# A change to a kernel

A Trainium2 kernel in raw Bass. Each change is traced through the code before it is run; then its result is given, and at the end why.

## The inputs

From the reference program:

~~~python
D_MODEL = 1024
BATCH = 1
SEQ = 256
DEPTH = 1
CHUNK = 64
D_RNN = 1024
RNN_BLOCKS = 16
RNN_BLOCK_DIM = D_RNN // RNN_BLOCKS
CONV_WIDTH = 4
LRU_C = 8.0
N_HEADS = 16
N_KV_HEADS = 4
HEAD_DIM = 64
D_ATTN = N_HEADS * HEAD_DIM
D_KV = N_KV_HEADS * HEAD_DIM
IDX_HEADS = 8
IDX_DIM = 64
TOPK_MAX = 256
D_FF = 4 * D_MODEL
N_BRANCHES = 2
EPS = 1e-6
SPLITS = (D_RNN, D_RNN, D_ATTN, D_KV, D_KV, IDX_HEADS * IDX_DIM, IDX_DIM, IDX_HEADS, N_BRANCHES * D_MODEL)
D_IN = D_RNN + D_RNN + D_ATTN + D_KV + D_KV + IDX_HEADS * IDX_DIM + IDX_DIM + IDX_HEADS + N_BRANCHES * D_MODEL
ATTN_HEADS = 4
QK_DIM = 64
V_DIM = 2 * QK_DIM
ATTN_WIDTH = ATTN_HEADS * V_DIM
ROPE_DIM = QK_DIM // 4
ROPE_THETA = 500000.0
Q_BLOCK = 128
HYENA_WIDTH = D_MODEL // 2
HYENA_ORDER = 2
FILTER_BANDS = 16
FILTER_EMB = 2 * FILTER_BANDS + 1
FILTER_HIDDEN = 64
DECAY_TARGET = 1e-2
FAST_DECAY_PCT = 0.3
SLOW_DECAY_PCT = 1.5
Q_COLS = ATTN_HEADS * 2 * QK_DIM
K_COLS = ATTN_HEADS * 2 * QK_DIM
def setup_inputs(seed=0):
    out = dict(first_inputs(seed))
    for name, value in second_inputs(seed + 1).items():
        if name != "x":
            out[name + "_2"] = value
    return out
def setup_inputs(seed=0):
    import zlib
    import numpy as np
    out = dict(_drawn_inputs(seed))
    spreads = {}
    factors = {'norm1_w': 2.788,
     'rg_ba': 8.0,
     'rg_bx': 8.0,
     'q_norm_w': 8.0,
     'k_norm_w': 8.0,
     'idx_k_norm_w': 3.891,
     'gate_b': 8.0,
     'norm2_w': 2.713,
     'norm1_g_2': 6.416,
     'short_conv_b_2': 8.0,
     'q_norm_g_2': 35.842,
     'k_norm_g_2': 42.098,
     'lambda_q1_2': 64.0,
     'lambda_k1_2': 32.542,
     'lambda_q2_2': 6.429,
     'lambda_k2_2': 200.0,
     'subln_g_2': 58.568,
     'filt_w1_2': 3.664,
     'filt_b1_2': 8.0,
     'filt_w2_2': 3.409,
     'filt_b2_2': 8.0,
     'filt_w3_2': 3.402,
     'filt_b3_2': 8.0,
     'filt_w_out_2': 3.257,
     'filt_freq_2': 8.0,
     'norm2_g_2': 23.841}
    for name, (base, spread) in spreads.items():
        noise = np.random.default_rng([zlib.crc32(name.encode()), seed]).standard_normal(out[name].shape)
        drawn = base * np.exp(spread * noise) if base else spread * noise
        out[name] = __import__('jax').numpy.asarray(drawn.astype(out[name].dtype))
    for name, factor in factors.items():
        out[name] = (out[name] * factor).astype(out[name].dtype)
    return out
~~~

## The kernel

This version passes the check below. Parts that the changes do not touch are left out, as marked.

~~~python
import math
from contextlib import ExitStack
import numpy as np
import concourse.bass as bass
from concourse import mybir
F32 = mybir.dt.float32
F32R = mybir.dt.float32r
ALU = mybir.AluOpType
ACT = mybir.ActivationFunctionType
AX = mybir.AxisListType
P = 128
T = 256
TT = T // P
D = 1024
KD = D // P
KV_HEADS, DH = 4, 64
# ... lines 17 to 24 left out
GROUP = P // CAP
# ... lines 26 to 29 left out
PIECE = 4
PIECES = 4
# ... lines 32 to 36 left out
VEC, _at = {}, 0
for _n, _w in (("norm1", 8), ("conv_w", 32), ("conv_b", 8), ("ba", 8), ("bx", 8), ("lam", 8), ("gate_b", 16),
               ("norm2", 8), ("norm1_2", 8), ("norm2_2", 8)):
    VEC[_n] = _at
    _at += _w
ROWS_A = _at
for _n, _w in (("sconv_w", 36), ("sconv_b", 12), ("qn", 1), ("kn", 1), ("ikn", 1), ("qn2", 1), ("kn2", 1),
               ("subln", 1), ("fb1", 1), ("fb2", 1), ("fb3", 1), ("freq", 1)):
    VEC[_n] = _at
    _at += _w
ROWS_B = _at - ROWS_A
# ... lines 48 to 93 left out
def two_layers(nc, I, table, cols, out):
    with ExitStack() as ctx:
        sems = {}
        def S(name):
            if name not in sems:
                sems[name] = ctx.enter_context(nc.semaphore(name.replace(" ", "_")))
            return sems[name]
# ... lines 101 to 105 left out
        vec = sb("vec", [P, ROWS_A + ROWS_B])
        with nc.sbuf_tensor("xh_parts", [P, 2 * KD, T], F32R) as xh_parts:
            pass
        xh = sb("xh", [P, 2 * KD, T])
        xT, hT = xh[:, 0:KD, :], xh[:, KD:2 * KD, :]
        with nc.sbuf_tensor("parts", [P, 8192], F32R) as parts:
            pass
        parts_room = sb("parts_room", [P, 8192])
        h_part = [parts[:, i * KD * T:(i + 1) * KD * T].rearrange("p (k t) -> p k t", k=KD) for i in range(2)]
        w_part = [parts[:, 4096 + i * 2048:6144 + i * 2048].rearrange("p (b k c) -> p b k c", b=PIECES, k=PIECE)
                  for i in range(2)]
        with nc.sbuf_tensor("tail_parts", [P, 2048], F32R) as tail_parts:
            pass
        tail = sb("tail", [P, 2048])
        sqr = tail[:, 0:1024].rearrange("p (i c) -> p i c", i=2)
# ... lines 121 to 126 left out
        with nc.sbuf_tensor("hidden_parts", [P, 24064], F32R) as hidden_parts:
# ... lines 128 to 131 left out
        arena = sb("arena", [P, 24064])
# ... lines 133 to 137 left out
        def V(name, k=0):
            return vec[:, VEC[name] + k:VEC[name] + k + 1]
# ... lines 140 to 147 left out
        def area_r(at, *shape):
            return hidden_parts[:, at:at + int(np.prod(shape))].rearrange("p (a b) -> p a b", b=shape[1])
# ... lines 150 to 152 left out
        def pair(v):
            return v.rearrange("p (a b) -> p a b", a=2)
# ... lines 155 to 188 left out
        xc = area(2080, 8, T)
        ra = area(4128, 8, T)
        ri = area(6176, 8, T)
# ... lines 192 to 197 stand in the diff
        iqT = area(14880, 4, T)
        ikpad = area(15904, 2, T)
# ... lines 200 to 211 left out
        gates_r = area(17440, 8, T)
        gates_a = area(14880, 8, T)
# ... lines 214 to 275 left out
        L2 = len(units)
# ... lines 277 to 283 left out
        RUN = 4
# ... lines 285 to 347 left out
        seq = {"bank": 0, "dense": 0}
        def done(job):
# ... lines 350 to 355 stand in the diff
        first_piece = {nh: HALF_PIECES * s for s, nh in enumerate(split_halves)}
        FF_PIECES = HALF_PIECES * len(split_halves)
# ... lines 358 to 371 left out
        def _(pe):
# ... lines 373 to 378 left out
            def wait_taken(job):
                b, n = bank_of[job]
                pe.wait_ge(emptied[b], n)
            def mm(o, l, r, first=True, last=True):
                return nc.tensor.matmul(o, lhsT=l, rhs=r, start=first, stop=last)
# ... lines 384 to 389 left out
            def dense_done(ins, job):
# ... lines 391 to 393 left out
                ins.then_inc(S("dense"), 1)
            def dense(n, h, src, nk=8):
                if h == 0:
                    slot_ready(n)
                w = slot_view(n, nk)
                ps = dense_bank((n, h))
                for t in range(2):
                    for k in range(nk):
# ... lines 402 to 408 stand in the diff
                        p = first_piece[(n, h)] + 2 * t + q
                        pe.wait_ge(S("pieces split"), p + 1)
                        for k in range(PIECE):
                            kk = PIECE * q + k
# ... lines 413 to 419 stand in the diff
                used_at[n] = ("pieces split", p + 1)
            def branch_split(n, h, src, counts, between=None):
                for i in range(2):
                    ps = take(4 + 2 * h + i, (n, 2 * h + i)) if n == L2 + 10 else dense_bank((n, 2 * h + i))
                    for t in range(2):
                        p = first_piece[(n, h)] + 2 * i + t
                        pe.wait_ge(S(split_at(p)[0]), split_at(p)[1])
                        for k in range(PIECE):
                            if h == 0 and i == 0 and t == 0:
                                pe.wait_ge(S("branch split"), counts[k])
# ... lines 430 to 437 left out
            def mixing_split(j):
                n, h = L2 + 12 + j // 2, j % 2
                ps = take((turn + j % 3) % 4, (n, h))
                for q in range(KD // PIECE):
                    for t in range(2):
                        p = first_piece[(n, h)] + 2 * q + t
                        pe.wait_ge(S(split_at(p)[0]), split_at(p)[1])
                        for k in range(PIECE):
                            kk = PIECE * q + k
                            if j == 0 and t == 0:
                                pe.wait_ge(S("branch split"), 6 + kk // 2)
# ... lines 449 to 456 left out
            def token_split(n, h_set, between):
                pss = [dense_bank((n, t)) for t in range(TT)]
                for k in range(KD):
                    p = first_piece[(n, 0)] + k
                    pe.wait_ge(S("pieces split"), p + 1)
                    pe.wait_ge(S("h split"), KD * h_set + k + 1)
                    for t in range(TT):
                        for m, (a, b) in enumerate(((0, 0), (0, 1), (1, 0))):
                            last = mm(pss[t][:, :], h_part[a][:, k, t * P:t * P + P],
                                      w_part[b][:, p % PIECES].rearrange("p k c -> p (k c)"),
                                      k == 0 and m == 0, k == KD - 1 and m == 2)
                    last.then_inc(S("pieces used"), 1)
                    if k == 3:
                        between()
                for t in range(TT):
                    dense_at[(n, t)] = ("pieces used", p + 1)
                used_at[n] = ("pieces split", p + 1)
# ... lines 474 to 635 left out
            halves = [(n, h) for n in range(6, 12) for h in range(2)]
# ... lines 637 to 645 left out
            for k in range(KD):
# ... lines 647 to 649 left out
                ps = take(4 + k % 4, ("rg", k))
                mm(ps[:, 0:T], wa[:, k, :], xc[:, k, :])
# ... lines 652 to 660 stand in the diff
                        ps = take(4 + 2 * jt + d, ("filter out", o, jt, d))
                        c = o * 1024 + d * 512
                        mm(ps[:, :], hid3[0:64, jt * P:jt * P + P], fwo[0:64, c:c + 512]).then_inc(S("filter out"), 1)
            def spectrum(o):
                pe.wait_ge(S("filter halves"), 2 * (o + 1))
# ... lines 666 to 668 left out
                    if jt:
                        last.then_inc(S("spectrum"), 1)
# ... lines 671 to 687 stand in the diff
                    pe.wait_ge(emptied[j], i + ub[j])
                    for t in range(2):
                        for q in range(KD // PIECE):
                            p = 4 * j + 2 * t + q
                            pe.wait_ge(S("pieces split"), i * 16 + (FF_PIECES + p + 1))
# ... lines 693 to 699 stand in the diff
                            last.then_inc(S("pieces used"), 1)
            for b in range(4):
                use[b] += 4
            ps = take(5, ("stats", 1))
            pe.wait_ge(S("squares of x summed"), 3)
            mm(ps[:, 0:T], mean_d, xsq2[:, 0, :]).then_inc(S("norm stats"), 1)
            ub = at["ff out"] = list(use)
            with pe.Fori(0, 4, 1) as i:
                for c in range(2):
                    pe.wait_ge(emptied[c], i + ub[c])
                    for q in range(UNIT_PIECES):
                        p = UNIT_PIECES * c + q
                        pe.wait_ge(S("pieces split"), i * 16 + (FF_PIECES + FF_IN_PIECES + p + 1))
                        pe.wait_ge(S("hidden split"), 2 * (q + 1))
                        for k in range(PIECE):
                            kk = PIECE * q + k
# ... lines 716 to 718 left out
                            if kk < 31:
                                last = mm(bank[c][:, 0:T], w_part[1][:, p % PIECES, k, :], f_part[0][:, kk, :], False, False)
                        last.then_inc(S("pieces used"), 1)
            for b in range(2):
                use[b] += 4
            norm_stats(2, hT, "squares", [k + 1 for k in range(KD)])
# ... lines 725 to 731 stand in the diff
                mm(ps[:, :], C("perm"), rot_q[:, i, :] if i < 2 else rot).then_inc(S("rotated"), 1)
            def q_stats(i):
                ps = take(7, ("q stats", i))
                pe.wait_ge(S("head squares"), 7 + i)
# ... lines 736 to 756 left out
            def to_time(o, banks):
                pe.wait_ge(S("products"), 2 * (o + 1))
                for t in range(2):
# ... lines 760 to 763 left out
                    else:
                        for c in range(2):
                            for m in range(4):
# ... lines 767 to 787 stand in the diff
                h, q = a // 2, a % 2
# ... lines 789 to 805 left out
            def sub_stats(i):
                first, heads = ((0, 2), (2, 1), (3, 1))[i]
                pe.wait_ge(S("out2 squares"), first + heads)
                ps = dense_bank(("sub", i))
                c = first % 2 * T
                mm(ps[:, 0:heads * T], mean_128, sqr[:, first // 2, c:c + heads * T]).then_inc(S("sub stats"), 1)
# ... lines 812 to 818 stand in the diff
                if a % 2:
# ... lines 820 to 871 left out
            def gather(b, at_g):
                for k in range(4):
                    for t in range(TT):
                        kk = 4 * (b - 6) + k
                        last = mm(bank[b][:, k * P:k * P + P], un[:, t, spaced(kk)], pick[:, t, at_g], t == 0, t == 1)
                last.then_inc(S("gathered"), 1)
            pe.wait_ge(S("un ready"), 2)
# ... lines 879 to 892 left out
            def experts(g, last_group):
# ... lines 894 to 958 left out
                for b in range(2):
                    pe.wait_ge(emptied[4 + b], g * (3 - b) + (ug[4 + b] + 1 - b))
                    pe.wait_ge(emptied[2 + b], g * 2 + (ug[2 + b] + 1))
                    for k in range(4):
                        kk = 4 * b + k
# ... lines 964 to 1001 left out
        def load_rows(engine, name, src, by=""):
            s = int(VEC[name] >= ROWS_A)
            r, (n, w) = VEC[name] - s * ROWS_A, src.shape
            dst = vrows[r:r + n, s, :]
            if w == DH:
                src, dst = src.unsqueeze(1).broadcast_to([1, 2, DH]), pair(dst)
            engine.dma_start(dst, src).then_inc(S(f"vectors {s} loaded{by}"), 16)
        @block.sync
        def _(sp):
# ... lines 1011 to 1013 left out
            first = cols["perm"][0]
# ... lines 1015 to 1026 left out
            def source_of(n):
# ... lines 1028 to 1030 left out
                first = g * GROUP + some * (u % RUN)
# ... lines 1032 to 1076 left out
            def load_spare(rows):
                v, e = SPARE // (2 * RUN), SPARE % RUN
                rows_of = I["w_gate_2"][0, e, P * RUN * v:P * RUN * (v + 1), :].rearrange("(p j) c -> p j c", j=RUN)
                for j in rows:
                    for h in range(2 if j == 2 else 1):
                        dst = pick[:, h, P:] if j == 2 else (hs, hhT.rearrange("p k s -> p (k s)"), None, hh)[j]
# ... lines 1083 to 1141 left out
        def _(act):
# ... lines 1143 to 1148 left out
            def empty(ins, job):
                ins.then_inc(emptied[bank_of[job][0]], 1)
            def wait_taken(job):
                act.wait_ge(emptied[bank_of[job][0]], bank_of[job][1])
            def ps(job):
                return bank[bank_of[job][0]]
# ... lines 1155 to 1159 left out
            A(xroot[:, 0:1], eps, ACT.Sqrt).then_inc(S("first root"), 1)
            act.wait_ge(S("x 0 loaded"), 16)
            A(xsquared[:, 0, :], xtok[:, 0, :], ACT.Square, accum_out=xsq[:, 0:1]).then_inc(S("x squares"), 1)
            act.wait_ge(S("x squares"), 1)
            act.wait_ge(S("x squares by vector"), 1)
            A(xroot, xsq, ACT.Sqrt, scale=1.0 / D, bias=eps).then_inc(S("x root"), 1)
            act.wait_ge(S("x scale"), 1)
# ... lines 1167 to 1179 left out
            def squares(ahead):
                for k in range(KD):
# ... lines 1182 to 1184 left out
                    A(hT[:, k, :], xT[:, k, :], ACT.Square).then_inc(S("squares"), 1)
# ... lines 1186 to 1195 left out
            def head_square(i, src, n=512):
                if i >= 2:
                    act.wait_ge(S("head stats"), i - 1)
                A(sqr[:, i % 2, 0:n], src, ACT.Square).then_inc(S("head squares"), 1)
            def half(n, h):
                act.wait_ge(*done((n, h)))
# ... lines 1202 to 1218 left out
                elif n in (6, 7):
                    k = 4 * (n - 6) + 2 * h
                    empty(A(gate[:, k:k + 2, :], pair(p[:, :]), ACT.Copy), (n, h))
                elif n in (8, 9, 10, 11):
                    k = 4 * (n - 8) + 2 * h
# ... lines 1224 to 1230 stand in the diff
                    act.wait_ge(loaded[n % RING], i * 16 + 16 * (n // RING + 1))
                if start + p >= PIECES:
                    act.wait_ge(S("pieces used"), i * 16 + (start + p - PIECES + 1))
                A(w_part[0][:, p % PIECES], piece_of(n, p), ACT.Copy).then_inc(S("pieces rounded"), 1)
# ... lines 1235 to 1241 left out
            def round_h(src, counter, counts):
                for k in range(KD):
                    act.wait_ge(S(counter), counts[k])
                    A(h_part[0][:, k, :], src[:, k, :], ACT.Copy).then_inc(S("h rounded"), 1)
            for b in range(4):
                wait_taken(("h", b))
            for k in range(KD):
# ... lines 1249 to 1255 stand in the diff
            act.wait_ge(S("ik"), 1)
            A(sqr[0:64, 1, 0:T], ps("ik")[0:64, 0:T], ACT.Square).then_inc(S("head squares"), 1)
# ... lines 1258 to 1301 left out
            half(5, 0)
# ... lines 1303 to 1310 stand in the diff
                act.wait_ge(S("maxima"), a + 1)
                for j in range(4):
# ... lines 1313 to 1318 stand in the diff
                if a:
                    act.wait_ge(S("att out"), a)
                empty(A(probT[:, 0, :], ps(("turn", a, 0))[:, :], ACT.Copy), ("turn", a, 0))
# ... lines 1322 to 1359 stand in the diff
                round_half(LATE + s)
            round_h(merged, "merged", [1 + k // 2 for k in range(KD)])
            keep_odd_lags(0)
            round_half(LATE + 5)
            round_half(LATE + 6)
            round_half(LATE + 7)
            def round_x(k):
                wait_taken((16 + k // 4, (k // 2) % 2))
                A(ff_part[0][:, k, :], xT[:, k, :], ACT.Copy, scale=V("norm2", k)).then_inc(S("h rounded"), 1)
# ... lines 1369 to 1376 left out
            def ff_bank(i, j, to):
# ... lines 1378 to 1384 left out
                A(f_part[0][:, bass.ds(i * 8 + 2 * j, 2), :], pair(relu2[:, j % 2, :]), ACT.Square)\
                    .then_inc(S("hidden rounded"), 1)
# ... lines 1387 to 1389 left out
            for h in range(2):
                A(xsq2[:, 4 * h:4 * h + 4, :], xT[:, 4 * h:4 * h + 4, :], ACT.Square).then_inc(S("squares of x"), 1)
# ... lines 1392 to 1403 left out
            def hy_half(j):
                n, h = L2 + j // 2, j % 2
                act.wait_ge(*done((n, h)))
# ... lines 1407 to 1412 left out
            def q_half(i):
                n, h = L2 + 3, i
                act.wait_ge(*done((n, h)))
# ... lines 1416 to 1420 left out
            def k_square(i):
                n, h = L2 + 4, i - 2
                act.wait_ge(*done((n, h)))
                head_square(6 + i, ps((n, h))[:, :])
            def round_branch(src, dst, k, tiles):
                A(dst[0][:, k:k + tiles, :], src[:, k:k + tiles, :], ACT.Copy).then_inc(S("branch rounded"), 1)
# ... lines 1427 to 1452 left out
            for a in range(8):
                h, q = a // 2, a % 2
                act.wait_ge(S("maxima2"), a + 1)
                for m in range(2):
                    ins = A(prob2[:, m, :], ps(("att2", a))[:, m * T:m * T + T], ACT.Exp, bias=nmx[:, m:m + 1],
                            scale=q_scale[:, 2 * a + m:2 * a + m + 1], accum_out=rsum[:, m:m + 1])
# ... lines 1459 to 1462 left out
                dst = (gates_d if a < 4 else gates_h)[:, 2 * (a % 4):2 * (a % 4) + 2, :]
# ... lines 1464 to 1536 left out
            for t in range(TT):
                empty(A(aff[:, t, :], ps(("logits", t))[:, 0:EXPERTS], ACT.Exp, bias=nmx[:, t:t + 1],
                        scale=rowscale[:, t:t + 1], accum_out=rsum[:, t:t + 1]), ("logits", t))
            for j in range(4):
                wait_taken(("x2", j))
            for t in range(TT):
                A(un[:, t, :], x2[:, t, :], ACT.Copy, scale=rowscale[:, t:t + 1]).then_inc(S("un ready"), 1)
# ... lines 1544 to 1548 left out
            with act.Fori(0, GROUPS, 1) as g:
# ... lines 1550 to 1552 left out
                A(spread, bank[4][:, 0:T], ACT.Copy).then_inc(emptied[4], 1)
# ... lines 1554 to 1557 left out
                A(hhT[:, 0:4, :], bank[4][:, :].rearrange("p (k s) -> p k s", k=4), ACT.Copy).then_inc(emptied[4], 1)
                act.wait_ge(S("lower half summed"), g + 1)
                A(eo[:, 0:512], bank[4][:, :], ACT.Copy).then_inc(emptied[4], 1)
                act.wait_ge(S("expert block"), g * BLOCKS + BLOCKS)
                A(eo[:, 512:1024], bank[5][:, :], ACT.Copy).then_inc(emptied[5], 1)
        @block.vector
        def _(dve):
# ... lines 1565 to 1570 left out
            def empty(ins, job):
                ins.then_inc(emptied[bank_of[job][0]], 1)
            def wait_taken(job):
                dve.wait_ge(emptied[bank_of[job][0]], bank_of[job][1])
            def ps(job):
                return bank[bank_of[job][0]]
# ... lines 1577 to 1580 left out
            X.tensor_tensor_reduce(xsquared[:, 1, :], xtok[:, 1, :], xtok[:, 1, :], 1.0, 0.0, ALU.mult, ALU.add, xsq[:, 1:2])\
                .then_inc(S("x squares by vector"), 1)
            dve.wait_ge(S("x root"), 1)
            X.reciprocal(xscale, xroot).then_inc(S("x scale"), 1)
            dve.wait_ge(S("x scale"), 1)
# ... lines 1586 to 1597 left out
            def rest_of_h(src, h_set, k):
                dve.wait_ge(S("h rounded"), KD * h_set + k + 1)
                X.tensor_tensor(h_part[1][:, k, :], src[:, k, :], h_part[0][:, k, :].bitcast(F32), ALU.subtract)\
                    .then_inc(S("h split"), 1)
            for k in range(KD):
                wait_taken(("h", k // 2))
                rest_of_h(hT, 0, k)
            dve.wait_ge(S("vectors 0 turned"), 1)
            empty(X.tensor_copy(vec[:, KD:ROWS_A], ps(("vec", 0))[:, KD:ROWS_A]), ("vec", 0))
            wait_taken(("vec", 0))
# ... lines 1608 to 1614 stand in the diff
                link(X.reciprocal(s_, s_))
                link(X.tensor_tensor(s_, s_, e, ALU.mult))
# ... lines 1617 to 1647 left out
            def rest_of_piece(i, p, first, start):
                n = first + p // UNIT_PIECES
                dve.wait_ge(S("pieces rounded"), i * 16 + (start + p + 1))
                X.tensor_tensor(w_part[1][:, p % PIECES], piece_of(n, p), w_part[0][:, p % PIECES].bitcast(F32),
                                ALU.subtract).then_inc(S("pieces split"), 1)
# ... lines 1653 to 1659 left out
            dve.wait_ge(S("vectors 1 turned"), 1)
            empty(X.tensor_copy(vec[:, ROWS_A:], ps(("vec", 1))[:, 0:ROWS_B]), ("vec", 1))
            wait_taken(("vec", 1))
# ... lines 1663 to 1701 left out
            def key_bias(q):
                w = work[:, q, 0:P * (q + 1)]
                X.tensor_scalar(w, w, TAKEN, FAR, ALU.not_equal, ALU.mult).then_inc(S("bias ready"), 1)
                dve.wait_ge(S("bias ready"), q + 1)
# ... lines 1706 to 1723 left out
            select_rounds(1, range(2, 5))
            rest_of_half(9)
# ... lines 1726 to 1732 stand in the diff
                if a:
                    dve.wait_ge(S(f"probs turned {(a - 1) % 2}"), a if a % 2 else a // 2)
                for i in range(2):
                    dve.wait_ge(S("att scores"), 2 * a + i + 1)
                    for half_ in range(2):
                        j = 2 * half_ + i
                        ins = X.tensor_tensor_reduce(prob[:, j, 0:keys], ps(("att", a, i))[:, half_ * keys:(half_ + 1) * keys],
                                                     work[:, q, 0:keys], 1.0, FAR, ALU.add, ALU.max, mx[:, j:j + 1])
                    empty(ins, ("att", a, i))
                for i in range(2):
                    wait_taken(("att", a, i))
# ... lines 1744 to 1749 stand in the diff
                keys = P * (q + 1)
                dve.wait_ge(S("exps"), 4 * a + 4)
                link(X.reciprocal(rsum, rsum))
# ... lines 1753 to 1758 stand in the diff
                    dve.wait_ge(S("att out"), a)
                    empty(X.tensor_copy(probT[:, 1, :], ps(("turn", a, 1))[:, :]), ("turn", a, 1))
                if a < 7:
# ... lines 1762 to 1767 stand in the diff
                for j in range(1, 4):
                    ins = X.scalar_tensor_tensor(xc[:, a, :], rnn[:, a, 1 + j:1 + j + T], V("conv_w", 8 * j + a),
                                                 xc[:, a, :], ALU.mult, ALU.add)
# ... lines 1771 to 1773 left out
            def split_norm(n, name, h_set):
                invert(T, ("stats", n))
                for k in range(KD + 1):
                    if k < KD:
                        X.scalar_tensor_tensor(hT[:, k, :], xT[:, k, :], V(name, k), rstd[:, 0:T], ALU.mult, ALU.mult)\
# ... lines 1779 to 1793 stand in the diff
                link(X.tensor_tensor(ri[:, sl, :], ri[:, sl, :], xc[:, sl, :], ALU.mult))
                for k in range(4 * h, 4 * h + 4):
                    ins = X.tensor_tensor_scan(ra[:, k, :], decay_a[:, k, :], ri[:, k, :], 0.0, ALU.mult, ALU.add)
                link(ins)
                dve.wait_ge(S("gelu"), 1)
                X.tensor_tensor(gate[:, sl, :], gate[:, sl, :], ra[:, sl, :], ALU.mult).then_inc(S("y rnn"), 1)
            def filter_window(o, jt):
# ... lines 1801 to 1812 left out
                wait_taken(("filter out", o, jt, 1))
# ... lines 1814 to 1837 stand in the diff
            def take_spectrum(o):
                for c in range(2):
# ... lines 1840 to 1842 left out
                    X.tensor_tensor(whole, ps(even)[:, :], apart, ALU.add)
                    if c == 0:
                        ins = X.tensor_tensor(apart, ps(even)[:, :], apart, ALU.subtract)
                    else:
                        ins = X.scalar_tensor_tensor(apart, ps(even)[:, :], -1.0, apart, ALU.mult, ALU.add)
# ... lines 1848 to 1857 stand in the diff
                if j < 3:
                    rest_of_half(LATE + 5 + j)
# ... lines 1860 to 1862 left out
                if j == 3:
                    rest_of_x(4)
                    rest_of_x(5)
# ... lines 1866 to 1873 stand in the diff
            rest_of_piece(0, PIECES - 1, FF_IN, FF_PIECES)
            dve.wait_ge(S("lambdas loaded"), 64)
            for v in range(2):
                ins = X.tensor_tensor_reduce(lamv[:, 2 * v, :], lamv[:, 2 * v, :], lamv[:, 2 * v + 1, :], 1.0, 0.0,
                                             ALU.mult, ALU.add, lam[:, v:v + 1])
                ins.then_inc(S("lambda dots"), 1)
            def ff_bank(i, j, to):
# ... lines 1881 to 1888 left out
                dve.wait_ge(S("hidden rounded"), i * 4 + (j + 1))
                X.tensor_tensor(f_part[1][:, bass.ds(i * 8 + 2 * j, 2), :], pair(fsq[:, j % 2, :]),
                                f_part[0][:, bass.ds(i * 8 + 2 * j, 2), :].bitcast(F32), ALU.subtract)\
                    .then_inc(S("hidden split"), 1)
# ... lines 1893 to 1901 left out
            def ff_out_tile(i, c, to):
# ... lines 1903 to 1911 left out
                X.tensor_tensor(scaled[:, c, 0], scaled[:, c, 0], scaled[:, c, 1], ALU.add).then_inc(S("hidden scaled"), 1)
                dve.wait_ge(S("hidden scaled"), i * 4 + (2 * c + 2))
                X.tensor_tensor(xk, scaled[:, c, 0].unsqueeze(1), xk, ALU.add).then_inc(emptied[c], 1)
            with dve.Fori(0, 3, 1) as i:
                for c in range(2):
# ... lines 1917 to 1923 stand in the diff
            link(X.tensor_scalar(lam[:, 4:5], lam[:, 4:5], -0.2, None, ALU.add))
            link(X.tensor_scalar(lam[:, 5:6], V("subln"), 0.8, None, ALU.mult))
            for k in range(12):
# ... lines 1927 to 1931 left out
                X.scalar_tensor_tensor(hyc[:, k, :], hyraw[:, k, 2:T + 2], V("sconv_w", 24 + k), hyc[:, k, :],
                                       ALU.mult, ALU.add).then_inc(S("short conv"), 1)
# ... lines 1934 to 1943 left out
            def finish_rope(i):
                dve.wait_ge(S("rotated"), i + 1)
                r = rot_q[:, i, :] if i < 2 else rot
                empty(X.tensor_tensor(pair(r), pair(ps(("rope", i))[:, :]), C("sin").unsqueeze(1).broadcast_to([P, 2, T]),
                                      ALU.mult), ("rope", i))
                wait_taken(("rope", i))
                if i < 2:
                    X.tensor_tensor(q2[:, 2 * i:2 * i + 2, :], pair(r), pair(rot2), ALU.add).then_inc(S("heads roped"), 1)
# ... lines 1952 to 1958 left out
            def multiply(o, m):
# ... lines 1960 to 1969 left out
                X.tensor_tensor(ya[:, 2 + m, :], ya[:, 2 + m, :], cross[:, 1, :], ALU.add).then_inc(S("products"), 1)
# ... lines 1971 to 2017 left out
            def norm_heads(i):
                first, heads = ((0, 2), (2, 1), (3, 1))[i]
# ... lines 2020 to 2246 left out
~~~

## The check

Each version is built for the chip and then run in the instruction-level simulator with its race detector on. The run must end, and the outputs must be finite and agree with the reference within bounds. A version can fail by a data race, a semaphore race, a deadlock, NaN or inf, wrong values, a read of memory that it has not written, or a refusal by the build. The simulator fills memory that was never written with NaN and refuses most reads of bytes that still belong to an earlier tile.

## Change 1, to the kernel above

~~~diff
--- before.py
+++ after.py
@@ -192,6 +192,7 @@
         gate = area(8224, 8, T)
         qT = area(10272, 8, T)
         yatt = qT
+        yatt_part = [xh_parts[:, KD:2 * KD, :], area_r(10272, 8, T)]
         kpad = area(12320, KV_HEADS, 2, T)
         merged = area(12320, 8, T)
         vtok = area(14368, 2, T)
@@ -350,6 +351,8 @@
             return S(dense_at[job][0]), dense_at[job][1]
         split_halves = [(n, h) for n in range(1, 12) for h in range(2)]
         EARLY = 10
+        ATTN = len(split_halves)
+        split_halves += [(12, h) for h in range(2)]
         LATE = len(split_halves)
         split_halves += [(n, h) for n in (14, 15, 16, 17) for h in range(2)]
         HALF_PIECES = 2 * KD // PIECE
@@ -402,7 +405,7 @@
                         c = (2 * h + t) * P
                         last = mm(ps[:, t * T:t * T + T], w[:, k, c:c + P], src[:, k, :], k == 0, k == nk - 1)
                 dense_done(last, (n, h))
-            def dense_split(n, h, h_set):
+            def dense_split(n, h, h_set, src=h_part):
                 ps = dense_bank((n, h))
                 for t in range(2):
                     for q in range(KD // PIECE):
@@ -413,7 +416,7 @@
                             if t == 0:
                                 pe.wait_ge(S("h split"), KD * h_set + kk + 1)
                             for m, (a, b) in enumerate(((0, 0), (0, 1), (1, 0))):
-                                last = mm(ps[:, t * T:t * T + T], w_part[a][:, p % PIECES, k, :], h_part[b][:, kk, :],
+                                last = mm(ps[:, t * T:t * T + T], w_part[a][:, p % PIECES, k, :], src[b][:, kk, :],
                                           kk == 0 and m == 0, kk == KD - 1 and m == 2)
                         last.then_inc(S("pieces used"), 1)
                 dense_at[(n, h)] = ("pieces used", p + 1)
@@ -652,9 +655,10 @@
                 mm(ps[:, T:2 * T], wx[:, k, :], xc[:, k, :]).then_inc(S("rg"), 1)
             for a in range(8):
                 wait_taken(("out", a))
-            for n in (12, 13):
-                for h in range(2):
-                    dense(n, h, yatt)
+            for h in range(2):
+                dense_split(12, h, 1, yatt_part)
+            for h in range(2):
+                dense(13, h, yatt)
             def filters(o):
                 for jt in range(2):
                     for d in range(2):
@@ -671,17 +675,17 @@
             pe.wait_ge(S("filter hidden"), 3)
             pe.wait_ge(S("filter out loaded"), 32)
             filters(0)
-            dense_split(14, 0, 1)
-            dense_split(14, 1, 1)
+            dense_split(14, 0, 2)
+            dense_split(14, 1, 2)
             filters(1)
-            dense_split(15, 0, 1)
-            dense_split(15, 1, 1)
+            dense_split(15, 0, 2)
+            dense_split(15, 1, 2)
             pe.wait_ge(S("late tables loaded"), 16)
             spectrum(0)
-            dense_split(16, 0, 2)
-            dense_split(16, 1, 2)
-            dense_split(17, 0, 2)
-            dense_split(17, 1, 2)
+            dense_split(16, 0, 3)
+            dense_split(16, 1, 3)
+            dense_split(17, 0, 3)
+            dense_split(17, 1, 3)
             ub = at["ff in"] = list(use)
             with pe.Fori(0, 4, 1) as i:
                 for j in range(4):
@@ -693,7 +697,7 @@
                             for k in range(PIECE):
                                 kk = PIECE * q + k
                                 if p < 2:
-                                    pe.wait_ge(S("h split"), 3 * KD + kk + 1)
+                                    pe.wait_ge(S("h split"), 4 * KD + kk + 1)
                                 for m, (a, b) in enumerate(((0, 0), (0, 1), (1, 0))):
                                     last = mm(bank[j][:, t * T:t * T + T], w_part[a][:, p % PIECES, k, :], ff_part[b][:, kk, :],
                                               kk == 0 and m == 0, kk == KD - 1 and m == 2)
@@ -725,7 +729,7 @@
             spectrum(1)
             for n in range(L2, L2 + 3):
                 for h in range(2):
-                    dense_split(n, h, 4)
+                    dense_split(n, h, 5)
             def rope(i):
                 wait_taken((L2 + 3 + i // 2, i % 2))
                 ps = take(6 if i == 2 else 7, ("rope", i))
@@ -767,21 +771,21 @@
                                 cc = (2 * t + c) * P
                                 last = mm(ps[:, c * T:c * T + T], ya[:, m, cc:cc + P], inv[:, m, :], m == 0, m == 3)
                     last.then_inc(S("hy time"), 1)
-            dense_split(L2 + 3, 0, 4)
+            dense_split(L2 + 3, 0, 5)
             turn_hy(0)
-            dense_split(L2 + 3, 1, 4)
+            dense_split(L2 + 3, 1, 5)
             rope(0)
             turn_hy(1)
             q_stats(0)
-            dense_split(L2 + 4, 0, 4)
+            dense_split(L2 + 4, 0, 5)
             rope(1)
             to_freq(0, 0, (4, 5))
             q_stats(1)
-            dense_split(L2 + 4, 1, 4)
+            dense_split(L2 + 4, 1, 5)
             head_stats(8)
             to_freq(0, 1, (4, 5))
             head_stats(9)
-            token_split(L2 + 5, 4, lambda: rope(2))
+            token_split(L2 + 5, 5, lambda: rope(2))
             to_time(0, (5, 6))
             rope(3)
             def att2_scores(a):
@@ -812,7 +816,7 @@
             halves = [(n, h) for n in range(L2 + 6, L2 + 10) for h in range(2)]
             att2_scores(0)
             for a in range(8):
-                dense_split(*halves[a], 4)
+                dense_split(*halves[a], 5)
                 att2_turn(a)
                 if a < 7:
                     att2_scores(a + 1)
@@ -1224,7 +1228,9 @@
                     if n == 8 and h == 0:
                         act.wait_ge(S("bias ready"), 2)
                     dst = gates_r[:, k:k + 2, :] if k < 8 else gates_a[:, k - 8:k - 6, :]
-                    empty(A(dst, pair(p[:, :]), ACT.Copy), (n, h))
+                    for i in range(2):
+                        ins = A(dst[:, i, :], p[:, i * T:i * T + T], ACT.Tanh, bias=V("gate_b", k + i), scale=0.5)
+                    empty(ins, (n, h))
             def round_piece(i, p, first, start):
                 n = first + p // UNIT_PIECES
                 if p % UNIT_PIECES == 0 or (isinstance(i, int) and p % HALF_PIECES == 0):
@@ -1249,7 +1255,7 @@
                 A(h_part[0][:, k, :], hT[:, k, :], ACT.Copy).then_inc(S("h rounded"), 1)
             round_half(0)
             half(0, 0)
-            act.wait_ge(S("lambda ready"), 1)
+            act.wait_ge(S("first vectors ready"), 2)
             A(lw[1], lw[1], ACT.Exp).then_inc(S("lambda exp"), 1)
             hidden_sine(0)
             half(0, 1)
@@ -1303,8 +1309,14 @@
             pad_keys(3)
             round_half(EARLY)
             half(5, 1)
+            def round_attention(g):
+                wait_taken(("out", 2 * g + 1))
+                A(yatt_part[0][:, 2 * g:2 * g + 2, :], yatt[:, 2 * g:2 * g + 2, :], ACT.Copy).then_inc(S("h rounded"), 2)
+            def round_piece_of_half(s, i):
+                n, h = split_halves[s]
+                round_piece(0, HALF_PIECES * h + i, n, first_piece[(n, 0)])
             halves = [(n, h) for n in range(6, 12) for h in range(2)]
-            ahead = iter(range(EARLY + 1, LATE))
+            ahead = iter(range(EARLY + 1, ATTN))
             for a in range(8):
                 g, q = a // 2, a % 2
                 keys = P * (q + 1)
@@ -1313,6 +1325,8 @@
                     c = 8 * g + 4 * q + 2 * (j % 2) + j // 2
                     A(prob[:, j, 0:keys], prob[:, j, 0:keys], ACT.Exp, bias=nmx[:, j:j + 1], scale=q1_scale[:, c:c + 1],
                       accum_out=rsum[:, j:j + 1]).then_inc(S("exps"), 1)
+                if a and a % 2 == 0:
+                    round_attention(a // 2 - 1)
                 round_half(next(ahead))
                 half(*halves.pop(0))
                 act.wait_ge(S("probs turned 0"), a + 1)
@@ -1322,38 +1336,41 @@
                 if a % 2:
                     if a < 7:
                         round_half(next(ahead))
+                    else:
+                        for i in range(HALF_PIECES - 1):
+                            round_piece_of_half(ATTN, i)
                     half(*halves.pop(0))
                 wait_taken((4 + a // 4, (a // 2) % 2))
                 A(xc[:, a, :], rnn[:, a, 1:T + 1], ACT.Identity, scale=V("conv_w", a), bias=V("conv_b", a))\
                     .then_inc(S("first tap"), 1)
+            round_piece_of_half(ATTN, HALF_PIECES - 1)
             for k in range(KD):
                 act.wait_ge(S("rg"), k + 1)
                 p = ps(("rg", k))
                 A(ra[:, k, :], p[:, 0:T], ACT.Sigmoid, bias=V("ba", k))
                 empty(A(ri[:, k, :], p[:, T:2 * T], ACT.Sigmoid, bias=V("bx", k)), ("rg", k))
+                if k == 1:
+                    round_attention(3)
+            round_piece_of_half(ATTN + 1, 0)
             act.wait_ge(S("conv"), 8)
             act.wait_ge(S("decay rate"), 2)
             for k in range(KD):
                 wait_taken(("rg", k))
                 A(decay_a[:, k, :], ra[:, k, :], ACT.Exp, scale=lru_c[:, k:k + 1])
                 A(ra[:, k, :], ra[:, k, :], ACT.Tanh, scale=lw[5][:, k:k + 1]).then_inc(S("decays"), 1)
+                if k in (1, 3, 5):
+                    round_piece_of_half(ATTN + 1, (k + 1) // 2)
+            for h in range(2):
+                act.wait_ge(S("one less squares"), h + 1)
+                A(xc[:, 4 * h:4 * h + 4, :], xc[:, 4 * h:4 * h + 4, :], ACT.Sqrt).then_inc(S("input scale"), 1)
             for n in (6, 7):
                 for h in range(2):
                     wait_taken((n, h))
             A(gate, gate, ACT.Gelu_apprx_tanh).then_inc(S("gelu"), 1)
-            for h in range(2):
-                act.wait_ge(S("one less squares"), h + 1)
-                A(xc[:, 4 * h:4 * h + 4, :], xc[:, 4 * h:4 * h + 4, :], ACT.Sqrt).then_inc(S("input scale"), 1)
             def keep_odd_lags(o):
                 for c in range(2):
                     act.wait_ge(S("spectrum"), 2 * o + c + 1)
                     empty(A(spec[:, o, 2 * c + 1, :], ps(("spec", o, 2 * c + 1))[:, :], ACT.Copy), ("spec", o, 2 * c + 1))
-            for n, gates, c in ((10, gates_a, 8), (8, gates_r, 0)):
-                for j in range(4):
-                    wait_taken((n + j // 2, j % 2))
-                for k in range(KD):
-                    ins = A(gates[:, k, :], gates[:, k, :], ACT.Sigmoid, bias=V("gate_b", c + k))
-                ins.then_inc(S("first gates opened"), 1)
             round_half(LATE + 0)
             round_h(gate, "y rnn", [1 + k // 4 for k in range(KD)])
             for s in range(1, 5):
@@ -1608,7 +1625,9 @@
             y, e, s_, qq, pp, neg = lw
             lamc = vec[:, VEC["lam"]:VEC["lam"] + 8]
             X.tensor_scalar(y, lamc, -1.0, 0.0, ALU.mult, ALU.max)
-            X.scalar_tensor_tensor(e, lamc, -1.0, lamc, ALU.mult, ALU.min).then_inc(S("lambda ready"), 1)
+            half_bias = vec[:, VEC["gate_b"]:VEC["gate_b"] + 16]
+            X.tensor_scalar(half_bias, half_bias, 0.5, None, ALU.mult).then_inc(S("first vectors ready"), 1)
+            X.scalar_tensor_tensor(e, lamc, -1.0, lamc, ALU.mult, ALU.min).then_inc(S("first vectors ready"), 1)
             def rate():
                 dve.wait_ge(S("lambda exp"), 1)
                 link(X.tensor_scalar(s_, e, 2.0, None, ALU.add))
@@ -1726,7 +1745,7 @@
             select_rounds(1, range(5, 8))
             key_bias(1)
             rest_of_half(EARLY)
-            ahead = iter(range(EARLY + 1, LATE))
+            ahead = iter(range(EARLY + 1, ATTN))
             def maxima(a):
                 g, q = a // 2, a % 2
                 keys = P * (q + 1)
@@ -1744,6 +1763,13 @@
                 X.scalar_tensor_tensor(pair(nmx), pair(mx), -1.0,
                                        q1_scale[:, 8 * g + 4 * q:8 * g + 4 * q + 4].rearrange("p (i s) -> p s i", i=2),
                                        ALU.mult, ALU.mult).then_inc(S("maxima"), 1)
+            def rest_of_attention(g):
+                dve.wait_ge(S("h rounded"), KD + 2 * g + 2)
+                X.tensor_tensor(yatt_part[1][:, 2 * g:2 * g + 2, :], yatt[:, 2 * g:2 * g + 2, :],
+                                yatt_part[0][:, 2 * g:2 * g + 2, :].bitcast(F32), ALU.subtract).then_inc(S("h split"), 2)
+            def rest_of_piece_of_half(s, i):
+                n, h = split_halves[s]
+                rest_of_piece(0, HALF_PIECES * h + i, n, first_piece[(n, 0)])
             maxima(0)
             for a in range(8):
                 g, q = a // 2, a % 2
@@ -1753,6 +1779,8 @@
                 for j in range(4):
                     ins = X.tensor_scalar(prob[:, j, 0:keys], prob[:, j, 0:keys], rsum[:, j:j + 1], None, ALU.mult)
                 ins.then_inc(S("probs"), 1)
+                if a and not q:
+                    rest_of_attention(g - 1)
                 rest_of_half(next(ahead))
                 if q:
                     dve.wait_ge(S("probs turned 1"), g + 1)
@@ -1762,6 +1790,9 @@
                     maxima(a + 1)
                 if q and a < 7:
                     rest_of_half(next(ahead))
+                if a == 7:
+                    for i in range(HALF_PIECES - 1):
+                        rest_of_piece_of_half(ATTN, i)
                 dve.wait_ge(S("att out"), a + 1)
                 empty(X.tensor_copy(yatt[:, 2 * g:2 * g + 2, q * P:q * P + P], pair(ps(("out", a))[:, 0:T])), ("out", a))
                 dve.wait_ge(S("first tap"), a + 1)
@@ -1779,15 +1810,33 @@
                             .then_inc(S("normed"), 1)
                     if k:
                         rest_of_h(hT, h_set, k - 1)
+            def open_attention(j):
+                n, h = 12 + j // 2, j % 2
+                dve.wait_ge(*done((n, h)))
+                empty(X.scalar_tensor_tensor(merged[:, 2 * j:2 * j + 2, :], gates_a[:, 2 * j:2 * j + 2, :], 1.0,
+                                             pair(ps((n, h))[:, :]), ALU.add, ALU.mult), (n, h))
+            rest_of_piece_of_half(ATTN, HALF_PIECES - 1)
+            rest_of_attention(3)
             for h in range(2):
                 sl = slice(4 * h, 4 * h + 4)
+                if h:
+                    rest_of_piece_of_half(ATTN + 1, 2)
+                    rest_of_piece_of_half(ATTN + 1, 3)
                 for k in range(4 * h, 4 * h + 4):
                     wait_taken(("rg", k))
                 link(X.tensor_tensor(ri[:, sl, :], ri[:, sl, :], xc[:, sl, :], ALU.mult))
+                if h == 0:
+                    rest_of_piece_of_half(ATTN + 1, 0)
+                    rest_of_piece_of_half(ATTN + 1, 1)
                 dve.wait_ge(S("decays"), 4 * h + 4)
                 link(X.tensor_tensor(xc[:, sl, :], decay_a[:, sl, :], decay_a[:, sl, :], ALU.mult))
                 X.scalar_tensor_tensor(flat(xc[:, sl, :]), flat(xc[:, sl, :]), 1.0, flat(ra[:, sl, :]), ALU.add, ALU.mult)\
                     .then_inc(S("one less squares"), 1)
+            for n in range(8, 12):
+                for h in range(2):
+                    wait_taken((n, h))
+            open_attention(0)
+            open_attention(1)
             for h in range(2):
                 sl = slice(4 * h, 4 * h + 4)
                 dve.wait_ge(S("input scale"), h + 1)
@@ -1814,24 +1863,20 @@
                 link(X.tensor_tensor(fdif[o][:, jt, :], fsum[o][:, jt, :], fone, ALU.subtract))
                 X.tensor_tensor(fsum[o][:, jt, :], fsum[o][:, jt, :], fone, ALU.add).then_inc(S("filter halves"), 1)
                 dve.wait_ge(S("filter halves"), 2 * o + jt + 1)
-            dve.wait_ge(S("first gates opened"), 2)
-            for j in range(4):
-                n, h = 12 + j // 2, j % 2
-                dve.wait_ge(*done((n, h)))
-                empty(X.tensor_tensor(merged[:, 2 * j:2 * j + 2, :], pair(ps((n, h))[:, :]), gates_a[:, 2 * j:2 * j + 2, :],
-                                      ALU.mult), (n, h))
+            open_attention(2)
             rest_of_half(LATE + 0)
+            open_attention(3)
             for k in range(KD):
                 dve.wait_ge(S("y rnn"), 1 + k // 4)
-                rest_of_h(gate, 1, k)
+                rest_of_h(gate, 2, k)
             dve.wait_ge(S("late tables loaded"), 16)
             for j in range(4):
                 filter_window(j // 2, j % 2)
                 rest_of_half(LATE + j + 1)
                 n, h = 14 + j // 2, j % 2
                 dve.wait_ge(*done((n, h)))
-                empty(X.tensor_tensor(pair(sqr[:, j % 2, :]), pair(ps((n, h))[:, :]), gates_r[:, 2 * j:2 * j + 2, :],
-                                      ALU.mult), (n, h))
+                empty(X.scalar_tensor_tensor(pair(sqr[:, j % 2, :]), gates_r[:, 2 * j:2 * j + 2, :], 1.0,
+                                             pair(ps((n, h))[:, :]), ALU.add, ALU.mult), (n, h))
                 wait_taken((n, h))
                 X.tensor_tensor(merged[:, 2 * j:2 * j + 2, :], merged[:, 2 * j:2 * j + 2, :], pair(sqr[:, j % 2, :]),
                                 ALU.add).then_inc(S("merged"), 1)
@@ -1848,10 +1893,10 @@
                     empty(ins, even)
             for k in range(KD):
                 dve.wait_ge(S("merged"), 1 + k // 2)
-                rest_of_h(merged, 2, k)
+                rest_of_h(merged, 3, k)
             take_spectrum(0)
             def rest_of_x(k):
-                dve.wait_ge(S("h rounded"), 3 * KD + k + 1)
+                dve.wait_ge(S("h rounded"), 4 * KD + k + 1)
                 X.scalar_tensor_tensor(ff_part[1][:, k, :], xT[:, k, :], V("norm2", k), ff_part[0][:, k, :].bitcast(F32),
                                        ALU.mult, ALU.subtract).then_inc(S("h split"), 1)
             for j in range(4):
@@ -1866,8 +1911,8 @@
                     rest_of_next(PIECES - 1, FF_IN, FF_PIECES)
                 n, h = 16 + j // 2, j % 2
                 dve.wait_ge(*done((n, h)))
-                empty(X.tensor_tensor(xT[:, 2 * j:2 * j + 2, :], pair(ps((n, h))[:, :]), xT[:, 2 * j:2 * j + 2, :],
-                                      ALU.add), (n, h))
+                empty(X.scalar_tensor_tensor(xT[:, 2 * j:2 * j + 2, :], pair(ps((n, h))[:, :]), 0.5,
+                                             xT[:, 2 * j:2 * j + 2, :], ALU.mult, ALU.add), (n, h))
                 wait_taken((n, h))
             rest_of_x(KD - 2)
             rest_of_x(KD - 1)
@@ -1917,7 +1962,7 @@
                     ff_out_tile(i, c, 32)
             for c in range(2):
                 ff_out_tile(3, c, 16)
-            split_norm(2, "norm1_2", 4)
+            split_norm(2, "norm1_2", 5)
             take_spectrum(1)
             dve.wait_ge(S("lambda exp"), 2)
             link(X.tensor_tensor(lam[:, 4:5], lam[:, 3:4], lam[:, 2:3], ALU.subtract))
~~~

### Trace

1. Inventory, in diff order.
- `yatt_part` is added: part 0 is the upper half of `xh_parts`, part 1 is `area_r(10272, 8, T)`.
- `ATTN` is set, halves (12,0) and (12,1) join `split_halves`, and `LATE` moves.
- `dense_split` gains `src`.
- PE: unit 12 becomes split with h_set 1, and unit 13 stays `dense(13, h, yatt)`.
- Later h_sets rise by one: 14 and 15 take 2, 16 and 17 take 3, the FF wait is 4*KD, layer two takes 5.
- ACT: gates become `Tanh` with scale 0.5; "lambda ready" becomes "first vectors ready" at 2.
- ACT: `round_attention` and single-piece rounding are added, `Sqrt` goes before Gelu, and the Sigmoid gate loop is removed.
- DVE: half bias, `rest_of_attention`, piece remainders, `open_attention`, (gate+1)*value products, and a 0.5 in the residual.

2. Piece numbers. `split_halves` held 11*2 = 22 entries, so ATTN = 22 and LATE = 24. With KD = 8 and PIECE = 4, HALF_PIECES = 4. Half 22 owns pieces 88..91 and half 23 owns 92..95. Late halves start at 96, and FF_PIECES = 32*4 = 128, a multiple of PIECES, so `p % PIECES` in the loops keeps its slot. `ahead` runs 11..21, eleven items. Eight trips plus three odd trips below 7 take eleven. The counts agree.

3. Can rounding and splitting of pieces 88..95 block? At a = 7, ACT rounds 88, 89, 90, which need "pieces used" 85, 86, 87. Those come from half 21, rounded at the start of that trip. The PE's place for that half is left out. Its operands are supplied, and before these pieces both ACT and DVE have already made the `probT` copies that the last output product needs. Piece 91 needs 88 used. Piece 92 needs 89 used, which needs "h split" for yatt. DVE does piece 91 and then `rest_of_attention(3)`, whose rounding sits at k == 1 of the rg loop, before ACT's piece 92. Pieces 93, 94 and 95 follow decays k = 1, 3, 5. DVE takes 92 and 93 before waiting for decays 4, and 94 and 95 after it. ACT raises decays 4 before rounding 94. No cycle shows.

4. "h rounded" and "h split" counts. After set 0 both stand at 8. `round_attention(g)` adds 2, and DVE waits for `KD + 2 * g + 2` = 10, 12, 14, 16, which match. PE waits for 9..16; the increments 10, 12, 14, 16 cover these. Gate parts then wait for 17..24, merged parts 25..32, FF 33..40, layer two from 41. Each shifted constant is consistent.

5. Is yatt complete when ACT rounds it? `wait_taken(("out", 2 * g + 1))` waits on the later DVE copy. The even copy is earlier on DVE's strict FIFO, with further DVE operations between. DVE then waits for ACT's rounding before its subtraction, so the remainder's order is closed too.

6. Is `hT` dead when part 0 overwrites it? DVE's `rest_of_h(hT, 0, k)` raised "h split" before the split products that ACT has since drained. Early PE products lie before those in PE order, and matmuls complete in program order. `squares` and `split_norm`, which write hT again, come much later. Nothing printed conflicts.

7. Gates. `half_bias` is scaled in place on DVE after `wait_taken(("vec", 0))`, and ACT waits for both increments before its first gate. sigmoid(x+b) = 0.5*(1+tanh(0.5x+0.5b)). DVE forms (tanh+1)*value for both branches, so `merged` is doubled. Projection is linear, and `pair(ps((n, h))[:, :]), 0.5` followed by the add of xT restores the factor. Each `scalar_tensor_tensor` has one PSUM tensor input, as PSUM access allows. The removed "first gates opened" wait is replaced by `wait_taken` on units 8..11.

8. `merged` (12320..14367) lies over `kpad`, whose score products precede the output products. `open_attention` also waits for unit 12 or 13. Moving `Sqrt` ahead of Gelu makes ACT wait for "one less squares" 2, which DVE raises without needing Gelu. That closes.

9. Which bytes does part 1 hold? `qT = area(10272, 8, T)` and `yatt = qT`. Part 1 is `area_r(10272, 8, T)`: `hidden_parts[:, at:at + ...]`, columns 10272..12319. `hidden_parts` has [P, 24064] in a closed `with`, followed by `arena = sb("arena", [P, 24064])`, the overlay pattern of `xh_parts` and `xh`. The body of `area` is left out, but the matching offsets and names place part 1 on yatt itself. `rest_of_attention` therefore does yatt := yatt - rounded(yatt) in place. Elementwise in place is harmless for unit 12, which reads part 0 and part 1.

10. Who reads yatt afterwards? PE runs `dense_split(12, h, 1, yatt_part)`, whose waits up to "h split" 16 mean that all four remainders have been written. Then it runs `dense(13, h, yatt)`. In `dense` the moving operand is `src[:, k, :]` alone, with no part 0 added. For k = 0 it gets the remainder of tile 0, and the same at k = 3 and k = 7. No line restores yatt.

11. What does unit 13 feed? Each unit gives 2*2*128 = 512 output columns. `open_attention(2)` and `open_attention(3)` use n = 13 and write `merged` tiles 4..7. The attention projection of model columns 512..1023 is thus the weights times a tiny rounding remainder, nearly zero. The rnn term is then added, and the result goes to the residual through units 16 and 17. The values are finite. The access is ordered: DVE write, "h split", PE wait, PE read. It is therefore neither a race nor an unwritten read.

12. Weighing. Piece counts, semaphore counts, gate algebra and reuse of hT all close on the printed lines. The one certain fault is that unit 13 reads yatt after its bytes have become the remainder, on every schedule. It loses half of layer one's attention output, far more than rounding error. The run is expected to finish with finite outputs that miss the reference.

Verdict before the run: it gives wrong values (chance of passing: 4 in 100).

### Result

The version read memory that it had not written, or went out of bounds.

~~~text
RuntimeError: Attempt to read data for sbuf tensor arena (id: 20) accessed memory that's potentially conflicting with
  - hidden_parts (line 127, 
~~~

## Trying a fix

Step 10 found it: `dense(13, h, yatt)` reads `arena` columns 10272..12319, last written through `hidden_parts` by `rest_of_attention`, the pair that the cut message names. Its values also lack part 0. Unit 13 has to read both parts through their own handles, adding no buffer or piece.

~~~diff
--- before.py
+++ after.py
@@ -404,5 +404,8 @@
                     for k in range(nk):
                         c = (2 * h + t) * P
-                        last = mm(ps[:, t * T:t * T + T], w[:, k, c:c + P], src[:, k, :], k == 0, k == nk - 1)
+                        moving = [v[:, k, :].bitcast(F32) for v in src] if isinstance(src, list) else [src[:, k, :]]
+                        for m, v in enumerate(moving):
+                            last = mm(ps[:, t * T:t * T + T], w[:, k, c:c + P], v, k == 0 and m == 0,
+                                      k == nk - 1 and m == len(moving) - 1)
                 dense_done(last, (n, h))
             def dense_split(n, h, h_set, src=h_part):
@@ -659,5 +662,5 @@
                 dense_split(12, h, 1, yatt_part)
             for h in range(2):
-                dense(13, h, yatt)
+                dense(13, h, yatt_part)
             def filters(o):
                 for jt in range(2):
~~~

Unit 13 now sums weights times part 0 and weights times part 1, which restores yatt's product, and the waits of unit 12 up to "h split" 16 already cover both parts. One completion increment per half stays, so no count moves. Risks are the matmul's acceptance of `bitcast(F32)` operands, and a second fault in left-out lines, such as another arena reader of those columns. Both look modest beside the closed fault. Chance of passing: 80 in 100.

The patched version passed the check.

The pass confirms that unit 13's read was the refused one and that the F32 view of both parts is accepted; the patched version was not run on a chip. The body of `area` is left out and the message is cut before it names the reading line: that part 1 lies exactly on `yatt` rests on the equal offsets and shapes, and that unit 13 was the reader rests on the patch, which alters no other read. The patch cures the fault: unit 13 again gets the whole attention output. It keeps the change, but unit 13 now makes two products per tile where it made one. Bytes of its own for the remainder, leaving `yatt` whole, would be another place to mend.

## Why change 1 failed

The rule that decides the case is in the stated check: most reads of bytes that still belong to another tensor are refused. Before the change, DVE wrote `yatt` and units 12 and 13 read it under one name, so the bytes belonged to their reader.

A chip would be harmed too (not run): by the code, unit 13 would multiply the remainder, not the attention output.

The trace in hindsight. Steps 9 to 11 found the overwritten bytes and the reader; the mistake is the last inference of step 11: "It is therefore neither a race nor an unwritten read". Synchronisation was checked, and that was taken to settle the read as well. The check has a separate condition, that most reads must not meet bytes that still belong to another tile. Step 9 itself noted that two tensors lie over one space. Put beside the stated check, a write under one name and a read under the other give a refusal before any output can be compared.

Step 9 also called the in-place remainder "harmless for unit 12". That holds, and the patched version keeps the remainder in place, but it says nothing of unit 13. The forecast in step 12, that the run finishes with finite outputs that miss the reference, is false for this check; it describes what the arithmetic would give if the read were allowed, which no run shows.

To carry over. When a change writes over a tensor's bytes through a second tensor name, list every later reader of those bytes under the old name. Under this check, most such reads, with no rewrite under the old name before them, are refused, however well they are ordered after the write.
